# A change to a kernel

A Trainium2 kernel in raw Bass. Each change is traced through the code before it is run; then its result is given, and at the end why.

## The inputs

From the reference program:

~~~python
D_MODEL = 1024
BATCH = 1
SEQ = 256
DEPTH = 2
GRID_W = 64
CTX_LEN = 256
N_HEADS = D_MODEL // 128
HEAD_DIM = 64
V_DIM = 2 * HEAD_DIM
QK_WIDTH = N_HEADS * 2 * HEAD_DIM
V_WIDTH = N_HEADS * V_DIM
F_GROUPS = 4
F_WIDTH = D_MODEL // 2
F_GROUP_DIM = F_WIDTH // F_GROUPS
IN_WIDTH = 2 * QK_WIDTH + V_WIDTH + F_WIDTH
Q_BLOCK = 128
ROPE_THETA = 10000.0
ROPE_AXIS_DIM = HEAD_DIM // 2
ROPE_HALF = ROPE_AXIS_DIM // 2
ATTN_SCALE = HEAD_DIM ** -0.5
N_EXPERTS = 16
N_GROUPS = 4
EXPERTS_PER_GROUP = N_EXPERTS // N_GROUPS
TOP_K = 2
D_EXPERT = D_MODEL // 2
EPS = 1e-6
kernel_name = "hybrid_diffattn_fourier_groupmoe_dit"
_drawn_inputs = setup_inputs
def setup_inputs(seed: int = 0) -> dict:
    key = jax.random.key(seed)
    ks = jax.random.split(key, 24)
    f32 = jnp.float32
    L, D = DEPTH, D_MODEL
    nrm = lambda k, shape, s: jax.random.normal(k, shape, f32) * s
    return {
        "x": nrm(ks[0], (BATCH, SEQ, D), 1.0),
        "c": nrm(ks[1], (BATCH, D), 1.0),
        "ctx": nrm(ks[2], (BATCH, CTX_LEN, D), 1.0),
        "c_ctx": nrm(ks[3], (D,), 1.0),
        "w_ada": nrm(ks[4], (L, D, 6 * D), 0.5 * D ** -0.5),
        "b_ada": nrm(ks[5], (L, 6 * D), 0.02),
        "g_norm1": 1.0 + nrm(ks[6], (L, D), 0.02),
        "w_in": nrm(ks[7], (L, D, IN_WIDTH), D ** -0.5),
        "lam_qk": nrm(ks[8], (L, 4, HEAD_DIM), 0.1),
        "g_subln": 1.0 + nrm(ks[9], (L, V_DIM), 0.02),
        "w_attn_out": nrm(ks[10], (L, V_WIDTH, D), V_WIDTH ** -0.5),
        "w_four_out": nrm(ks[11], (L, F_WIDTH, D), F_WIDTH ** -0.5),
        "w_gate": nrm(ks[12], (L, D, 2 * D), D ** -0.5),
        "b_gate": nrm(ks[13], (L, 2 * D), 0.02),
        "w_out": nrm(ks[14], (L, D, D), D ** -0.5),
        "g_norm2": 1.0 + nrm(ks[15], (L, D), 0.02),
        "w_router": nrm(ks[16], (D, N_EXPERTS), D ** -0.5),
        "b_router": nrm(ks[17], (N_EXPERTS,), 0.01),
        "w_e_gate": nrm(ks[18], (L, N_EXPERTS, D, D_EXPERT), D ** -0.5),
        "w_e_up": nrm(ks[19], (L, N_EXPERTS, D, D_EXPERT), D ** -0.5),
        "w_e_down": nrm(ks[20], (L, N_EXPERTS, D_EXPERT, D), D_EXPERT ** -0.5),
        "g_final": 1.0 + nrm(ks[21], (D,), 0.02),
    }
def setup_inputs(seed=0):
    import zlib
    import numpy as np
    out = dict(_drawn_inputs(seed))
    spreads = {}
    factors = {'g_norm1': 4.028, 'lam_qk': 3.019, 'g_subln': 3.098, 'b_gate': 4.179, 'g_final': 2.75}
    for name, (base, spread) in spreads.items():
        noise = np.random.default_rng([zlib.crc32(name.encode()), seed]).standard_normal(out[name].shape)
        drawn = base * np.exp(spread * noise) if base else spread * noise
        out[name] = __import__('jax').numpy.asarray(drawn.astype(out[name].dtype))
    for name, factor in factors.items():
        out[name] = (out[name] * factor).astype(out[name].dtype)
    return out
~~~

## The kernel

This version passes the check below. Parts that the changes do not touch are left out, as marked.

~~~python
import math
from contextlib import ExitStack
import numpy as np
import concourse.bass as bass
from concourse import mybir
F32 = mybir.dt.float32
F32R = mybir.dt.float32r
I32 = mybir.dt.int32
U32 = mybir.dt.uint32
ACT = mybir.ActivationFunctionType
ALU = mybir.AluOpType
AX = mybir.AxisListType
P = 128
D = 1024
KT = D // P
T = 512
SEQ = 256
DEPTH = 2
HEADS = 8
HD = 64
FW = D // 2
FG = FW // P
NE = 16
DE = D // 2
KE = DE // P
EPS = 1e-6
ATT_SCALE = HD ** -0.5
BIG = 3.0e38
CK = 2
CW = 512
RAW = 8
SPL = 4
AG = 6 * D // CW
AC = 256
AROWS = 32
C0 = 30
CPAD = 62
AB = 4
WS = 4
BANKS = 7
EXP_CHUNKS = 12
CAP = (128, 80)
FAR = 1024
V_BADA, V_G1, V_G2, V_BG, V_SUB, V_GF, V_C = 0, 48, 56, 64, 80, 81, 89
V_ROWS = 105
C_ID, C_ONE, C_TRI = 0, 128, 256
C_RC, C_RS = 384, 640
C_CD = 896
C_CL, C_SL = 1152, 1664
C_KG, C_KE = 2176, 2180
C_IOTA, C_TOK = 2196, 2324
C_ROW = 2332
C_COLS = 2333
# ... lines 54 to 67 left out
    a = 2 * np.pi * np.outer(p, p) / P
    t[:, C_CD:C_CD + P] = np.cos(a) / np.sqrt(P)
    t[:, C_CD + P:C_CD + 2 * P] = np.sin(a) / np.sqrt(P)
    for k in range(2):
        b = 2 * np.pi * np.outer(k * P + p, tok) / SEQ
        t[:, C_CL + k * SEQ:C_CL + (k + 1) * SEQ] = np.cos(b) / np.sqrt(SEQ)
        t[:, C_SL + k * SEQ:C_SL + (k + 1) * SEQ] = -np.sin(b) / np.sqrt(SEQ)
    t[:, C_KG:C_KG + 4] = 4 - np.arange(4)
    t[:, C_KE:C_KE + NE] = NE - np.arange(NE)
    t[:, C_IOTA:C_IOTA + P] = p[None, :]
    for k in range(4):
        t[:, C_TOK + 2 * k:C_TOK + 2 * k + 2] = (k * P + p - FAR)[:, None]
    t[:, C_ROW] = p
    return t.astype(np.float32)
def steps_of(layer):
    return ([("F", 0), ("GF", 0), ("GF", 1), ("WF", 0)] + [("QK", g) for g in range(4)]
            + [("V", 0), ("V", 1), ("GA", 0), ("GA", 1), ("WA", 0), ("WA", 1), ("WO", 0), ("WO", 1)])
def stream_of(layer):
    return [(s, ch) for s in steps_of(layer) for ch in range(4)]
ADA_GROUPS = [(0, g) for g in range(4)] + [(0, g) for g in range(4, AG)] + [(1, g) for g in range(AG)]
ADA_PARTS = (4, AG, 2 * AG)
ADA_AT = {}
for _b in range(4, 2 * AG):
    ADA_AT[((_b - 4) * 12 + 7) // 5] = _b
def build(nc, x, c, ctx_tok, c_ctx, w_ada, b_ada, g_norm1, w_in, lam_qk, g_subln, w_attn_out,
          w_four_out, w_gate, b_gate, w_out, g_norm2, w_router, b_router, w_e_gate, w_e_up,
          w_e_down, g_final, consts, out):
    es = ExitStack()
    base = -(-nc.sbuf_base // 64) * 64
    at = [base]
    def place(nbytes):
        o = at[0]
        at[0] += -(-nbytes // 32) * 32
        assert at[0] <= nc.sbuf_usable_end, (at[0], nc.sbuf_usable_end)
        return o
    def view(name, shape, dt, offset):
        return nc.alloc_sbuf_tensor_at(name, shape, dt, offset=offset)
    KB = 1024
    o_raw, o_hi, o_lo = place(RAW * 4 * KB), place(SPL * 4 * KB), place(SPL * 4 * KB)
    raw = view("w_raw", [P, RAW, CK, CW], F32, o_raw)
    whi4 = view("w_hi", [P, SPL, CK, CW], F32R, o_hi)
    wlo4 = view("w_lo", [P, SPL, CK, CW], F32R, o_lo)
    cst = view("cst", [P, C_COLS], F32, place(C_COLS * 4))
    rX, rH, rQ, rV, rG = place(16 * KB), place(32 * KB), place(32 * KB), place(16 * KB), place(32 * KB)
    X = view("x_feat", [P, KT, T], F32, rX)
    E = view("att_e", [P, 2, 2, T], F32, rX)
    A = view("att_a", [P, 2, T], F32, rX + 8 * KB)
    AT = view("att_at", [P, 2, T], F32, rX + 12 * KB)
    Hhi = view("h_hi", [P, KT, T], F32R, rH)
    Hlo = view("h_lo", [P, KT, T], F32R, rH + 16 * KB)
    O = view("o_tok", [P, 4, HEADS, P], F32, rH)
# ... lines 119 to 122 left out
    QK = view("qk", [P, 2 * HEADS, T], F32, rQ)
# ... lines 124 to 139 left out
    V = view("v_tok", [P, 4, D], F32, rV)
    FT = view("f_feat", [P, FG, T], F32, rV)
# ... lines 142 to 149 left out
    G = view("g_four", [P, KT, T], F32, rG)
    GA = view("g_attn", [P, KT, T], F32, rG + 16 * KB)
    Y = view("dft_y", [P, 2, FG, 2, 2 * P], F32, rG + 16 * KB)
# ... lines 153 to 161 left out
    def small(name, shape, dt=F32):
        return view(name, shape, dt, place(int(np.prod(shape[1:])) * 4))
# ... lines 164 to 184 left out
    arec = small("arec", [P, 4, 2])
# ... lines 186 to 191 left out
    def passing(name, shape, dt=F32):
        o = r_at[0]
        r_at[0] += -(-int(np.prod(shape[1:])) * 4 // 32) * 32
        return view(name, shape, dt, o)
# ... lines 196 to 227 left out
    ps = es.enter_context(nc.psum_tensor("ps", [P, 8, 512], F32))
    ROWS = 2 * T + 4 * P
    xkeep = nc.dram_tensor("xkeep", (P, KT * T), F32).ap()
    hbuf = nc.dram_tensor("hbuf", (T, D), F32).ap()
    hsort = nc.dram_tensor("hsort", (ROWS, D), F32).ap()
    ybuf = nc.dram_tensor("ybuf", (ROWS, D), F32).ap()
    def sem(name):
        return es.enter_context(nc.semaphore(name))
    def per_layer(*names):
        return [[sem(f"{name}_{i}") for i in range(DEPTH)] for name in names]
# ... lines 238 to 245 left out
    cond_sig, cond_ready = sem("cond_sig"), sem("cond_ready")
    ada_rows, ada_used = sem("ada_rows"), sem("ada_used")
    mod_a, mod_b = sem("mod_a"), sem("mod_b")
    n_sq, n_squ, n_xn, n_hf, n_hi, n_lo = (sem(f"n_{k}") for k in ("sq", "squ", "xn", "hf", "hi", "lo"))
    norms = {"n1_0": 0, "n2_0": 1, "n1_1": 2, "n2_1": 3}
    x_kept, x_back, roped, z_hi = per_layer("x_kept", "x_back", "roped", "z_hi")
    lam_in, lam_s, lam_e = sem("lam_in"), sem("lam_s"), sem("lam_e")
    a_s, a_neg, a_exp, a_comb, a_tr, a_trc, a_pv, a_oc = (
        sem(f"a_{k}") for k in ("s", "neg", "exp", "comb", "tr", "trc", "pv", "oc"))
    o_ss, o_std, o_nrm, ot_h, ot_l, m_f, m_h, m_l = per_layer(
# ... lines 256 to 270 left out
    tiles = [[0, 1, 2, 3], [2, 3]]
    items = [[(h, q) for h in range(HEADS) for q in tiles[i]] for i in range(DEPTH)]
    first_item = [0, len(items[0])]
    keys = lambda q: SEQ if q < 2 else T
    def w_chunk(w, k0, n0):
        return w[k0 * P:(k0 + CK) * P, n0:n0 + CW].rearrange("(k p) n -> p k n", p=P)
    def chunk_of(i, s, ch):
        kind = s[0]
        if kind == "WF":
            return w_chunk(w_four_out[i], CK * (ch % 2), CW * (ch // 2))
        w, n0 = {"F": (w_in[i], 3 * D), "GF": (w_gate[i], D), "QK": (w_in[i], 0), "V": (w_in[i], 2 * D),
                 "GA": (w_gate[i], 0), "WA": (w_attn_out[i], 0), "WO": (w_out[i], 0)}[kind]
        return w_chunk(w, CK * ch, n0 + CW * s[1])
    mix0, exp0 = [], []
    n = 0
    for i in range(DEPTH):
        mix0.append(n)
        n += len(stream_of(i))
        exp0.append(n)
        n += NE * EXP_CHUNKS
    assert all(v % RAW == 0 for v in exp0)
    place_of = [{sc: mix0[i] + n for n, sc in enumerate(stream_of(i))} for i in range(DEPTH)]
    ADA_TURN = {("V", 0): 1, ("WA", 1): 2}
    ada_part_of = lambda b: next(p_ for p_, e_ in enumerate(ADA_PARTS) if b < e_)
    ada_ends = {e_ - 1: p_ for p_, e_ in enumerate(ADA_PARTS)}
    turn_at = {place_of[0][(s, 0)]: p_ for s, p_ in ADA_TURN.items()}
    for n, b in ADA_AT.items():
        assert n < place_of[0][(("WA", 0), 0)]
        assert b not in ada_ends or n < place_of[0][({v: k for k, v in ADA_TURN.items()}[ada_ends[b]], 0)]
    plan, owner = {}, []
    def add_tile(key, by):
        plan[key] = len(owner)
        owner.append(by)
    dft = [[(s, g) for s in range(i, 2) for g in range(FG)] for i in range(DEPTH)]
    for k in range(KT):
        add_tile(("x0", k), "act" if k % 2 else "dve")
    add_tile(("vec", 0), "dve")
    for i in range(DEPTH):
        add_tile((i, "n1"), "act")
        if i == 0:
            add_tile(("ada", 0), "dve")
            add_tile(("vec", 1), "dve")
        for s in steps_of(i):
            if i == 0 and s in ADA_TURN:
                add_tile(("ada", ADA_TURN[s]), "dve")
            if s == ("GF", 0):
                for sg_ in dft[i]:
                    add_tile((i, "Y") + sg_, "act")
            if s == ("GF", 1):
                for sg_ in dft[i]:
                    add_tile((i, "Z") + sg_, "dve")
            if s == ("WA", 0):
                for h in range(HEADS):
                    add_tile((i, "OT", h), "act")
            if s == ("WO", 1):
                add_tile((i, "n2"), "act")
            for t in range(8 if s[0] == "WF" else 4):
                add_tile((i, s[0], s[1], t), "dve" if s[0] in ("WF", "WA", "WO") else "act")
        add_tile((i, "log"), "act")
        add_tile((i, "aff"), "dve")
# ... lines 331 to 336 left out
        for k in range(KT):
            if i == 0:
                add_tile((i, "yT", k), "dve")
            else:
                add_tile(("last", k), "act" if k % 2 else "dve")
    finish = {key: plan[(key[0], "WO", 1, 3)] + 0.5 if key[1:] == ("n2",) else t for key, t in plan.items()}
    done_at, signals = {}, 0
    for key in sorted(plan, key=finish.get):
        i = key[0]
        if key[1:] and key[1] in ("F", "GF", "WF", "QK", "V", "GA", "WA", "WO") and key[3] % 4 == 3:
            last = 3 if key[1] != "WF" else 1 + 2 * (key[3] // 4)
            done_at[key] = (w_used, place_of[i][(key[1:3], last)] + 1)
        else:
            signals += 1
            done_at[key] = (tile_done, signals)
    def bank(key):
        return ps[:, plan[key] % BANKS, :]
    def emptied(t):
        by = owner[t]
        return (free_act if by == "act" else free_dve), sum(1 for o in owner[:t + 1] if o == by)
    def take_tile(eng, key):
        t = plan[key]
        if t >= BANKS:
            s, v = emptied(t - BANKS)
            eng.wait_ge(s, v)
    def wait_tile(eng, key):
        eng.wait_ge(*done_at[key])
    def wait_emptied(eng, key):
        eng.wait_ge(*emptied(plan[key]))
    def wait_all_emptied(eng, key):
        for by, s_ in (("act", free_act), ("dve", free_dve)):
            eng.wait_ge(s_, sum(1 for o in owner[:plan[key] + 1] if o == by))
    def scaled(n, it, per):
        return n if it is None else n + it * per
    def slot(n):
        return n % WS if n < exp0[0] else n % RAW
    def raw_value(n, it, per):
        if n < exp0[0]:
            return 16 * (n // WS + 1)
        before = exp0[0] // WS if slot(n) < WS else 2 * AG * 4 // AB
        v = 16 * (before + (n - exp0[0]) // RAW + 1)
        return v if it is None else v + it * (16 * (per // RAW))
    def load(sp, n, src, it=None, per=0):
        if n >= exp0[0] and n < exp0[0] + RAW and slot(n) >= WS:
            sp.wait_ge(ada_used, 2 * AG * 4)
        elif it is not None or n >= WS:
            sp.wait_ge(lo_ready, scaled(n - (WS if n < exp0[0] + WS else RAW) + 1, it, per))
        sp.dma_start(raw[:, slot(n), :, :], src).then_inc(raw_in[slot(n)], 16)
    def load_ada(sp, b):
        layer, g = ADA_GROUPS[b]
        for ch in range(4):
            m = 4 * b + ch
            if m >= AB:
                sp.wait_ge(ada_used, m - AB + 1)
            sp.dma_start(raw[:, WS + m % AB, :, :], w_chunk(w_ada[layer], CK * ch, CW * g)).then_inc(raw_in[WS + m % AB], 16)
    def in_experts(n):
        return any(exp0[i] <= n < exp0[i] + NE * EXP_CHUNKS for i in range(DEPTH))
    def ring(n):
        return 2 * SPL if in_experts(n) else SPL
    def whi(n):
        r = n % ring(n)
        return (whi4 if r < SPL else whi8)[:, r % SPL, :, :]
    def wlo(n):
        r = n % ring(n)
        return (wlo4 if r < SPL else wlo8)[:, r % SPL, :, :]
    def split_hi(act, n, it=None, per=0):
        act.wait_ge(raw_in[slot(n)], raw_value(n, it, per))
        if it is not None or n >= SPL:
            act.wait_ge(w_used, scaled(n - ring(n) + 1, it, per))
        act.activation(whi(n), raw[:, slot(n), :, :], ACT.Copy).then_inc(hi_ready, 1)
    def split_lo(dve, n, it=None, per=0):
        dve.wait_ge(hi_ready, scaled(n + 1, it, per))
        dve.tensor_tensor(wlo(n), raw[:, slot(n), :, :], whi(n).bitcast(F32), ALU.subtract).then_inc(lo_ready, 1)
    def product(pe, acc, sh, sl, mh, ml, first, last):
        pe.matmul(acc, sh, mh, start=first, stop=False, skip_group_check=True)
        pe.matmul(acc, sh, ml, start=False, stop=False, skip_group_check=True)
        return pe.matmul(acc, sl, mh, start=False, stop=last, skip_group_check=True)
    def turned(t, cap):
        return t[:, :, :].rearrange("p (b k) t -> p b k t", k=4)[:, :, :, 0:cap]
    def turned_ps(b0, nb, cap):
        return ps[:, b0:b0 + nb, 0:4 * cap].rearrange("p b (k t) -> p b k t", k=4)
    def spread(ap, shape):
        return ap.to_broadcast(shape)
    def load_vectors(eng, i):
        rows = [(V_C, c[0], 8), (V_C + 8, c_ctx, 8), (V_BADA, b_ada[i], 48), (V_G1, g_norm1[i], 8),
                (V_G2, g_norm2[i], 8), (V_BG, b_gate[i], 16), (V_SUB, g_subln[i], 1), (V_GF, g_final, 8)]
        for r, src, k in rows:
            eng.dma_start((vrow, vrow1)[i][r:r + k, :], src.rearrange("(k p) -> k p", p=P)).then_inc(vec_in[i], 16)
    block = es.enter_context(nc.Block())
    @block.sync
    def _(sp):
        sp.dma_start(cst[:, 0:C_TRI], consts[:, 0:C_TRI]).then_inc(cst_in, 16)
        for s_, src in enumerate((ctx_tok, x)):
            sp.dma_start(tok0[:, 2 * s_:2 * s_ + 2, :], src[0].rearrange("(t p) n -> p t n", p=P)).then_inc(tok_in, 16)
        load_vectors(sp, 0)
        first4 = stream_of(0)[:WS]
        for n, (s, ch) in enumerate(first4):
            load(sp, n, chunk_of(0, s, ch))
        for b in range(4):
            load_ada(sp, b)
        sp.dma_start(cst[:, C_TRI:], consts[:, C_TRI:]).then_inc(cst2_in, 16)
        load_ada(sp, 4)
        ada_loads = {n + WS - 1: b + 1 for n, b in ADA_AT.items() if b + 1 < 2 * AG}
        for i in range(DEPTH):
            if i:
                sp.wait_ge(y_in[3], 32 * i)
            for n, (s, ch) in enumerate(stream_of(i)):
                if i == 0 and n < WS:
                    continue
                load(sp, mix0[i] + n, chunk_of(i, s, ch))
                if i == 0 and n in ada_loads:
                    load_ada(sp, ada_loads[n])
            nb = exp0[i]
            def weights(n, w, e, it=None):
                for ch in range(4):
                    if w is w_e_down:
                        src = w[i, e, ch * P:(ch + 1) * P, :].rearrange("p (h n) -> p h n", h=2)
                    else:
                        src = w[i, e, CK * ch * P:CK * (ch + 1) * P, :].rearrange("(p k) n -> p k n", k=CK)
                    load(sp, n + ch, src, it, 24)
            for e in range(2):
                weights(nb + 8 * e, w_e_gate, e)
                weights(nb + 8 * e + 4, w_e_up, e)
            with sp.Fori(0, NE // 2 - 1) as it:
                for j in range(2):
                    weights(nb + 16 + 12 * j, w_e_down, 2 * it + j, it)
                    weights(nb + 20 + 12 * j, w_e_gate, 2 * it + j + 2, it)
                    weights(nb + 24 + 12 * j, w_e_up, 2 * it + j + 2, it)
            for e in (NE - 2, NE - 1):
                weights(nb + EXP_CHUNKS * NE - 4 * (NE - e), w_e_down, e)
            sp.wait_ge(rt_loc[i], 1)
            over = sp.value_load(most[0:1, 0:1], min_val=0, max_val=T)
            nt = len(tiles[i])
            with sp.If(over > CAP[i]):
# ... lines 471 to 492 left out
    def _(pool):
# ... lines 494 to 505 left out
        for i in range(DEPTH):
# ... lines 507 to 509 left out
            pool.wait_ge(x_kept[i], 16)
            pool.wait_ge(a_oc, first_item[i] + len(items[i]))
            pool.dma_start(X[:, :, :].rearrange("p k t -> p (k t)"), xkeep).then_inc(x_back[i], 16)
            cap = CAP[i]
            pool.sem_inc(y_free[i], 2)
            def fetch(e):
                if e >= 2:
                    pool.wait_ge(e_xt, NE * i + e - 1)
                pool.indirect_dma_start(xg[0:cap, e % 2, :], None, hbuf,
                                        bass.IndirectOffsetOnAxis(ap=ids[0:cap, e:e + 1], axis=0),
                                        bounds_check=T - 1, oob_is_err=False).then_inc(e_in[e % 2], 16)
            def store(e):
                pool.wait_ge(e_ya, NE * i + e + 1)
                pool.wait_ge(e_yd, NE * i + e + 1)
                if e:
                    pool.wait_ge(e_out[i][(e - 1) % 2], 16 * ((e + 1) // 2))
                    pool.sem_inc(y_free[i], 1)
                pool.indirect_dma_start(ybuf, bass.IndirectOffsetOnAxis(ap=row_of[0:cap, e:e + 1], axis=0),
                                        ytile[0:cap, e % 2, :], None,
                                        bounds_check=ROWS - 1, oob_is_err=False).then_inc(e_out[i][e % 2], 16)
# ... lines 530 to 560 left out
    def _(pe):
        def turn_vectors(i, src):
            take_tile(pe, ("vec", i))
            pe.wait_ge(vec_in[i], 16 * 8)
            pe.transpose(bank(("vec", i))[:, 0:V_ROWS], src[0:V_ROWS, :], ident[0:V_ROWS, 0:V_ROWS]).then_inc(tile_done, 1)
# ... lines 566 to 572 left out
        turn_vectors(0, vrow)
        def ada_chunk(b, ch):
            layer, g = ADA_GROUPS[b]
            part = ada_part_of(b)
            m_ = 4 * b + ch
            first = ch == 0 and b == (0, *ADA_PARTS)[part]
            last = ch == 3 and b in ada_ends
            if first and part:
                pe.wait_ge(ada_rows, part)
            pe.wait_ge(raw_in[WS + m_ % AB], 16 * (m_ // AB + 1))
            for k in range(CK):
                at_g = cond[:, CK * ch + k, C0 - 2 * g:C0 - 2 * g + AROWS]
                for half in range(2):
                    r0 = AROWS * (2 * k + half)
                    m = pe.matmul(ps[r0:r0 + AROWS, 7, 0:AC], at_g, raw[:, WS + m_ % AB, k, half * AC:(half + 1) * AC],
                                  start=first, stop=last, skip_group_check=True)
            m.then_inc(ada_used, 1)
        def ada_turn(part):
            take_tile(pe, ("ada", part))
            pe.wait_ge(ada_rows, part + 1)
            for ct in range(2):
                m = pe.transpose(bank(("ada", part))[:, ct * P:(ct + 1) * P], ada_row[part][:, ct * P:(ct + 1) * P], ident)
            m.then_inc(tile_done, 1)
        def norm_sum(name, key, c0, ks=range(KT)):
            o = KT * norms[name]
            if ks[0] == 0:
                take_tile(pe, key)
            for k in ks:
                pe.wait_ge(n_sq, o + k + 1)
                m = pe.matmul(bank(key)[:, c0:T], ones, sq[:, k % 2, c0:T], start=k == 0, stop=k == KT - 1)
                m.then_inc(n_squ if k < KT - 1 else tile_done, 1)
        def by_weights(n, ch, keys_, c0, moving, chunks):
            pe.wait_ge(lo_ready, n + 1)
            for k in range(CK):
                kt = CK * ch + k
                for ct in range(4):
# ... lines 609 to 611 left out
                    m = product(pe, bank(keys_[ct])[:, c0:T], whi(n)[:, k, wcol], wlo(n)[:, k, wcol],
                                moving[0][:, kt, c0:T], moving[1][:, kt, c0:T], kt == 0, kt == CK * chunks - 1)
                    if kt == CK * chunks - 1 and ct < 3:
                        m.then_inc(tile_done, 1)
            m.then_inc(w_used, 1)
        def by_tokens(n, ch, keys_):
            pe.wait_ge(lo_ready, n + 1)
            for k in range(CK):
                kt = CK * ch + k
                for t in range(4):
# ... lines 622 to 624 left out
                    m = product(pe, bank(keys_[t])[:, :], Hhi[:, kt, tc], Hlo[:, kt, tc], whi(n)[:, k, :], wlo(n)[:, k, :],
                                kt == 0, kt == KT - 1)
                    if kt == KT - 1 and t < 3:
                        m.then_inc(tile_done, 1)
            m.then_inc(w_used, 1)
        def dft_channels(i):
            for s, g in dft[i]:
                key = (i, "Y", s, g)
                take_tile(pe, key)
                wait_emptied(pe, (i, "F", 0, g))
                for t in range(2):
                    c0 = s * SEQ + t * P
                    m = pe.matmul(bank(key)[:, t * 2 * P:(t + 1) * 2 * P], FT[:, g, c0:c0 + P], cs(C_CD, 2 * P),
                                  start=True, stop=True, skip_group_check=True)
                m.then_inc(tile_done, 1)
        def dft_tokens(i):
            for s, g in dft[i]:
                key = (i, "Z", s, g)
                take_tile(pe, key)
                wait_emptied(pe, (i, "Y", s, g))
                for t in range(2):
                    pe.matmul(bank(key)[:, 0:SEQ], Y[:, s, g, t, 0:P], cs(C_CL + t * SEQ, SEQ), start=t == 0, stop=False)
                    m = pe.matmul(bank(key)[:, 0:SEQ], Y[:, s, g, t, P:2 * P], cs(C_SL + t * SEQ, SEQ), start=False,
                                  stop=t == 1)
                m.then_inc(tile_done, 1)
        def attention(i):
            wait_all_emptied(pe, (i, "GA", 1, 3))
            pe.wait_ge(roped[i], 2 * HEADS)
            pe.wait_ge(ada_rows, 3)
            its, f = items[i], first_item[i]
            for j in range(len(its) + 3):
                if j < len(its):
                    h, q = its[j]
                    if j >= 2:
                        pe.wait_ge(a_exp, 2 * (f + j - 1))
                    for m_ in range(2):
                        d = slice(m_ * HD, (m_ + 1) * HD)
                        m = pe.matmul(ps[:, 2 * (j % 2) + m_, 0:keys(q)], QK[d, h, q * P:(q + 1) * P],
                                      QK[d, HEADS + h, 0:keys(q)], start=True, stop=True)
                    m.then_inc(a_s, 1)
                t = j - 2
                if 0 <= t < len(its):
                    h, q = its[t]
                    pe.wait_ge(a_comb, f + t + 1)
                    if t >= 2:
                        pe.wait_ge(a_trc, f + t - 1)
                    for k in range(keys(q) // P):
                        m = pe.transpose(ps[:, 4 + t % 2, k * P:(k + 1) * P], A[:, t % 2, k * P:(k + 1) * P], ident)
                    m.then_inc(a_tr, 1)
                t = j - 3
                if t >= 0:
                    h, q = its[t]
                    pe.wait_ge(a_trc, f + t + 1)
                    if t >= 2:
                        pe.wait_ge(a_oc, f + t - 1)
                    nk = keys(q) // P
                    for k in range(nk):
                        m = pe.matmul(ps[:, 6 + t % 2, 0:P], AT[:, t % 2, k * P:(k + 1) * P],
                                      V[:, k, h * P:(h + 1) * P], start=k == 0, stop=k == nk - 1, skip_group_check=True)
                    m.then_inc(a_pv, 1)
            for h in range(HEADS):
                pe.wait_ge(o_nrm[i], h + 1)
                take_tile(pe, (i, "OT", h))
                for q in tiles[i]:
                    m = pe.transpose(bank((i, "OT", h))[:, q * P:(q + 1) * P], O[:, q, h, :], ident)
                m.then_inc(tile_done, 1)
        pe.wait_ge(filled, 3)
        pe.wait_ge(cond_ready, 1)
        for n in range(16):
            if n < KT:
                norm_sum("n1_0", (0, "n1"), 0, [n])
            ada_chunk(n // 4, n % 4)
        ada_turn(0)
        turn_vectors(1, vrow1)
        for i in range(DEPTH):
            c0 = col0[i]
            if i:
                norm_sum(f"n1_{i}", (i, "n1"), 0)
            else:
                pe.wait_ge(cst2_in, 16)
            for (s, ch), n in place_of[i].items():
                kind = s[0]
                if (s, ch) == (("GF", 0), 0):
# ... lines 708 to 710 left out
                if (s, ch) == (("WO", 1), 3):
                    norm_sum(f"n2_{i}", (i, "n2"), c0, range(4))
                if i == 0 and n in turn_at:
                    ada_turn(turn_at[n])
                if kind == "WF":
# ... lines 716 to 718 left out
                elif kind == "V":
                    by_tokens(n, ch, [(i, "V", s[1], t) for t in range(4)])
                elif kind == "WA":
                    if (s[1], ch) == (0, 0):
                        attention(i)
                    if s[1] == 0:
                        pe.wait_ge(ot_l[i], CK * (ch + 1))
                    by_weights(n, ch, [(i, "WA", s[1], t) for t in range(4)], c0, (OThi, OTlo), 4)
                elif kind == "WO":
                    if s[1] == 0:
                        pe.wait_ge(m_l[i], CK * (ch + 1))
                    by_weights(n, ch, [(i, "WO", s[1], t) for t in range(4)], c0, (Hhi, Hlo), 4)
                else:
                    if kind == "F":
                        pe.wait_ge(n_lo, KT * i + CK * (ch + 1))
                    by_weights(n, ch, [(i, kind, s[1], t) for t in range(4)], 0 if kind == "QK" and s[1] >= 2 else c0,
                               (Hhi, Hlo), 4)
                if i == 0 and n in ADA_AT:
                    for ch_ in range(4):
                        ada_chunk(ADA_AT[n], ch_)
            norm_sum(f"n2_{i}", (i, "n2"), c0, range(4, KT))
            pe.wait_ge(small_in, 32)
# ... lines 741 to 779 left out
            def turn_tokens(e, j):
                pe.wait_ge(e_in[j], (8 * cb + 16) + (e - j) * 8)
                pe.wait_ge(e_xl, cb + e)
                for k in range(KT):
                    d0 = (k // CK) * CK * P + k % CK
                    m = pe.transpose(ps[:, 4 + k // 4, (k % 4) * cap:(k % 4 + 1) * cap],
                                     xg[0:cap, j, d0:d0 + CK * P - 1:CK], ident[0:cap, 0:cap])
                m.then_inc(e_xt, 1)
            def into_hidden(n, e, m_, it=None):
                if m_ == 0:
                    pe.wait_ge(e_xl, cb + e + 1)
# ... lines 791 to 800 left out
            def turn_hidden(e):
                pe.wait_ge(e_he, cb + e + 1)
                for k in range(KE):
                    m = pe.transpose(ps[:, 6, k * cap:(k + 1) * cap], he[0:cap, k * P:(k + 1) * P], ident[0:cap, 0:cap])
                m.then_inc(e_ht, 1)
            def down(n, e, it=None):
                pe.wait_ge(e_hl, cb + e + 1)
                pe.wait_ge(e_ya, cb + e)
                pe.wait_ge(e_yd, cb + e)
                for ch in range(4):
                    pe.wait_ge(lo_ready, scaled(n + ch + 1, it, 24))
                    for half in range(2):
                        m = product(pe, ps[0:cap, 2 + half, :], hehi[:, ch, 0:cap], helo[:, ch, 0:cap], whi(n + ch)[:, half, :],
                                    wlo(n + ch)[:, half, :], ch == 0, ch == KE - 1)
                    m.then_inc(w_used, 1)
# ... lines 816 to 883 left out
    def _(act):
        act.wait_ge(filled, 3)
        norm_tile = {"n1_0": (0, "n1"), "n2_0": (0, "n2"), "n1_1": (1, "n1"), "n2_1": (1, "n2")}
        def warm(func):
            act.activation(warmed[:, :], epst[:, :], func)
        def norm_squares(name, c0, ready, ks=range(KT)):
            o = KT * norms[name]
            if ks[0] == 0:
                warm(ACT.Sqrt)
            for k in ks:
                wait_emptied(act, ready(k))
                if k >= 2:
                    act.wait_ge(n_squ, o - norms[name] + k - 1)
                act.activation(sq[:, k % 2, c0:T], X[:, k, c0:T], ACT.Square).then_inc(n_sq, 1)
        def norm_rms(name, c0):
            key = norm_tile[name]
            wait_tile(act, key)
            act.activation(std[:, c0:T], bank(key)[:, c0:T], ACT.Sqrt, bias=epst[:, 0:1], scale=1.0 / D).then_inc(free_act, 1)
        def norm_apply(name, c0, scale, bias, split):
            o, os = KT * norms[name], KT * (norms[name] // 2)
            for k in range(KT):
                act.wait_ge(n_xn, o + k + 1)
                if split and k >= 2:
                    act.wait_ge(n_lo, os + k - 1)
                dst = hf[:, k % 2] if split else h2T[:, k]
# ... lines 909 to 912 left out
                if split:
                    act.wait_ge(n_hf, o + k + 1)
                    act.activation(Hhi[:, k, :], hf[:, k % 2, :], ACT.Copy).then_inc(n_hi, 1)
        def empty_ada(part):
            act.wait_ge(ada_used, 4 * ADA_PARTS[part])
            act.activation(ada_row[part][:, :], ps[:, 7, 0:AC], ACT.Copy).then_inc(ada_rows, 1)
        def empty_step(i, s):
            c0, kind = col0[i], s[0]
            if kind in ("WF", "WO"):
                return
            for t in range(4):
                key = (i, kind, s[1], t)
                b = 4 * s[1] + t
                if kind == "WA":
                    act.wait_ge(m_f[i], b + 1)
                    act.activation(Hhi[:, b, c0:T], G[:, b, c0:T], ACT.Copy).then_inc(m_h[i], 1)
# ... lines 929 to 932 left out
                elif kind == "QK":
                    cc = 0 if s[1] >= 2 else c0
                    if i == 0 and b == 0:
                        act.wait_ge(pad_out, 16 * (ROWS // P - T // P))
                    m = act.activation(QK[:, b, cc:T], bank(key)[:, cc:T], ACT.Copy)
                elif kind == "V":
                    m = act.activation(V[:, t, s[1] * CW:(s[1] + 1) * CW], bank(key)[:, :], ACT.Copy)
                else:
                    off = V_BG + (0 if kind == "GA" else 8) + b
                    if kind == "GA" and b == 0:
                        act.wait_ge(roped[i], 2 * HEADS)
                    m = act.activation((GA if kind == "GA" else G)[:, b, c0:T], bank(key)[:, c0:T], ACT.Sigmoid,
                                       bias=vec[i][:, off:off + 1])
                m.then_inc(free_act, 1)
        def attention(i):
            warm(ACT.Exp)
            act.wait_ge(x_kept[i], 16)
            its = items[i]
            for j in range(len(its) + 4):
                if j == len(its):
                    warm(ACT.Sqrt)
                if j < len(its):
                    q, b = its[j][1], j % 2
                    act.wait_ge(a_neg, first_item[i] + j + 1)
                    if j >= 2:
                        act.wait_ge(a_comb, first_item[i] + j - 1)
                    for m_ in range(2):
                        act.activation(E[:, b, m_, 0:keys(q)], ps[:, 2 * b + m_, 0:keys(q)], ACT.Exp,
                                       bias=aneg[:, b, m_:m_ + 1], scale=ATT_SCALE,
                                       accum_out=asum[:, b, m_:m_ + 1]).then_inc(a_exp, 1)
                t = j - 2
                if 0 <= t < len(its):
                    q, b = its[t][1], t % 2
                    act.wait_ge(a_tr, first_item[i] + t + 1)
                    if t >= 2:
                        act.wait_ge(a_pv, first_item[i] + t - 1)
                    act.activation(AT[:, b, 0:keys(q)], ps[:, 4 + b, 0:keys(q)], ACT.Copy).then_inc(a_trc, 1)
                t = j - 4
                if t >= 0:
                    h, q = its[t]
                    c = (q - tiles[i][0]) * HEADS + h
                    act.wait_ge(a_oc, first_item[i] + t + 1)
                    if t >= 4:
                        act.wait_ge(o_ss[i], t - 3)
                    act.activation(osq[:, t % 4, :], O[:, q, h, :], ACT.Square, accum_out=oss[:, c:c + 1]).then_inc(o_ss[i], 1)
            act.wait_ge(o_ss[i], len(its))
            no = len(tiles[i]) * HEADS
            act.activation(ostd[:, 0:no], oss[:, 0:no], ACT.Sqrt, bias=epst[:, 0:1], scale=1.0 / P).then_inc(o_std[i], 1)
            for h in range(HEADS):
                key = (i, "OT", h)
                wait_tile(act, key)
                if h >= 2:
                    act.wait_ge(ot_l[i], h - 1)
                act.activation(ot32[:, h % 2, col0[i]:T], bank(key)[:, col0[i]:T], ACT.Identity,
                               scale=gsub[:, 0:1]).then_inc(free_act, 1)
                wait_emptied(act, key)
                act.activation(OThi[:, h, col0[i]:T], ot32[:, h % 2, col0[i]:T], ACT.Copy).then_inc(ot_h[i], 1)
        def dft_channels(i):
            for s, g in dft[i]:
                key = (i, "Y", s, g)
                wait_tile(act, key)
                act.activation(Y[:, s, g, :, :].rearrange("p t n -> p (t n)"), bank(key), ACT.Copy).then_inc(free_act, 1)
        def dft_tokens(i):
            for s, g in dft[i]:
                key = (i, "Z", s, g)
                wait_tile(act, key)
                act.activation(Zhi[:, g, s * SEQ:(s + 1) * SEQ], bank(key)[:, 0:SEQ], ACT.Copy).then_inc(z_hi[i], 1)
# ... lines 1000 to 1006 left out
        for ch in range(4):
            split_hi(act, ch)
        act.wait_ge(lam_s, 1)
        act.activation(lexp[:, :], lsum[:, :], ACT.Exp).then_inc(lam_e, 1)
        empty_ada(0)
        act.wait_ge(cst2_in, 16)
        act.activation(tokr[:, :, :].rearrange("p t u -> p (t u)"), cs(C_TOK, 8), ACT.Copy)
        for i in range(DEPTH):
# ... lines 1015 to 1023 left out
            norm_apply(f"n1_{i}", 0, lambda k, s: sc1[i][:, k, s:s + 1], lambda k, s: mod[i][:, k, s:s + 1], True)
            at_chunk = {n: sc for sc, n in place_of[i].items()}
            for n in range(n0 + 4, exp0[i] + SPL):
                s, ch = at_chunk.get(n - SPL, (None, 0))
                if ch == 3:
                    empty_step(i, s)
                if i == 0 and ADA_AT.get(n - SPL) in ada_ends:
                    empty_ada(ada_ends[ADA_AT[n - SPL]])
                if n - 3 == place_of[i][(("GF", 0), 0)]:
                    dft_channels(i)
                if n - 3 == place_of[i][(("GF", 1), 0)]:
                    dft_tokens(i)
                if n - SPL == place_of[i][(("WA", 0), 0)]:
                    attention(i)
                if n < exp0[i]:
                    split_hi(act, n)
                if n == place_of[i][(("WO", 1), 3)]:
                    norm_squares(f"n2_{i}", col0[i], lambda k: (i, "WO", 0, k), range(4))
            norm_squares(f"n2_{i}", col0[i], lambda k: (i, "WO", k // 4, k % 4), range(4, KT))
# ... lines 1043 to 1057 left out
            def tokens_hi(e):
                act.wait_ge(e_xt, cb + e + 1)
                act.activation(turned(xhi, cap), turned_ps(4, 2, cap), ACT.Copy).then_inc(e_xh, 1)
            def splits(n, count, it=None):
                for ch in range(count):
                    split_hi(act, n + ch, it, 24)
            def gated(n, e, it=None, first=False):
                if not first:
                    act.wait_ge(e_he, cb + e)
                act.wait_ge(w_used, scaled(n, it, 24))
                act.activation(sg[0:cap, :], ps[0:cap, 0, :], ACT.Silu).then_inc(e_sig, 1)
            def hidden_hi(e):
                act.wait_ge(e_ht, cb + e + 1)
                act.activation(turned(hehi, cap), turned_ps(6, 1, cap), ACT.Copy).then_inc(e_hh, 1)
            def result(n, e, j, it=None):
                act.wait_ge(w_used, scaled(n, it, 24))
                act.wait_ge(y_free[i], e + 1)
                act.activation(ytile[0:cap, j, 0:CW], ps[0:cap, 2, :], ACT.Copy).then_inc(e_ya, 1)
            act.wait_ge(w_used, nb)
            splits(nb, 4)
# ... lines 1078 to 1109 left out
            with act.If(over > CAP[i]):
                with act.Fori(0, NE * len(tiles[i])) as r:
                    act.wait_ge(f_pe[i], r * 4 + 2)
                    act.activation(sg[:, :], ps[:, 0, :], ACT.Sigmoid).then_inc(f_act[i], 1)
                    act.wait_ge(f_dve[i], r * 5 + 5)
        warm(ACT.Sqrt)
# ... lines 1116 to 1124 left out
    def _(dve):
        chain = [0]
        def link(ins):
            chain[0] += 1
            ins.then_inc(dve_chain, 1)
            dve.wait_ge(dve_chain, chain[0])
        def stt(o, a, s, b, op0, op1):
            return dve.scalar_tensor_tensor(out=o, in0=a, scalar=s, in1=b, op0=op0, op1=op1)
        def norm_inverse(name, c0):
            key = {"n1_0": (0, "n1"), "n2_0": (0, "n2"), "n1_1": (1, "n1"), "n2_1": (1, "n2")}[name]
            wait_emptied(dve, key)
            link(dve.reciprocal(rinv[:, c0:T], std[:, c0:T]))
        def norm(name, c0, split):
            o, os = KT * norms[name], KT * (norms[name] // 2)
            for k in range(KT + 1):
                if k < KT:
                    if k >= 2:
                        dve.wait_ge(n_hf, o + k - 1)
                    dve.tensor_tensor(xn[:, k % 2, c0:T], X[:, k, c0:T], rinv[:, c0:T], ALU.mult).then_inc(n_xn, 1)
                if split and k >= 1:
                    dve.wait_ge(n_hi, os + k)
                    dve.tensor_tensor(Hlo[:, k - 1, :], hf[:, (k - 1) % 2, :], Hhi[:, k - 1, :].bitcast(F32),
                                      ALU.subtract).then_inc(n_lo, 1)
# ... lines 1148 to 1167 left out
        def empty_step(i, s, half=1):
# ... lines 1169 to 1179 left out
            elif kind == "WF":
                for t in range(4 * half, 4 * half + 4):
# ... lines 1182 to 1184 left out
                    dve.tensor_tensor(G[:, t, c0:T], bank(key)[:, c0:T], G[:, t, c0:T], ALU.mult).then_inc(free_dve, 1)
            elif kind == "WA":
                for t in range(4):
                    b, key = 4 * s[1] + t, (i, "WA", s[1], t)
                    wait_tile(dve, key)
                    ga = GA[:, b, c0:T]
# ... lines 1191 to 1208 left out
        def attention(i):
            link(dve.tensor_scalar(gsub[:, :], vec[i][:, V_SUB:V_SUB + 1], 1.0 - lam_init[i], None, ALU.mult))
            its = items[i]
            for j in range(len(its) + 3):
                if j < len(its):
                    q, b = its[j][1], j % 2
                    dve.wait_ge(a_s, first_item[i] + j + 1)
                    link(dve.tensor_reduce(amax[:, b, :], ps[:, 2 * b:2 * b + 2, 0:keys(q)], AX.X, ALU.max))
                    dve.tensor_scalar(aneg[:, b, :], amax[:, b, :], -ATT_SCALE, None, ALU.mult).then_inc(a_neg, 1)
                if 1 <= j <= len(its):
                    q, b = its[j - 1][1], (j - 1) % 2
                    dve.wait_ge(a_exp, 2 * first_item[i] + 2 * j)
                    r4 = (j - 1) % 4
                    link(dve.reciprocal(arec[:, r4, :], asum[:, b, :]))
                    link(stt(arec1[:, b:b + 1], arec[:, r4, 1:2], nlam[:, i:i + 1], asum[:, b, 0:1], ALU.mult, ALU.mult))
                    e0, e1 = E[:, b, 0, 0:keys(q)], E[:, b, 1, 0:keys(q)]
                    if j >= 3:
                        dve.wait_ge(a_tr, first_item[i] + j - 2)
                    stt(A[:, b, 0:keys(q)], e1, arec1[:, b:b + 1], e0, ALU.mult, ALU.add).then_inc(a_comb, 1)
                t = j - 3
                if t >= 0:
                    h, q = its[t]
                    dve.wait_ge(a_pv, first_item[i] + t + 1)
                    dve.tensor_scalar(O[:, q, h, :], ps[:, 6 + t % 2, 0:P], arec[:, t % 4, 0:1], None,
                                      ALU.mult).then_inc(a_oc, 1)
            tl, c0 = tiles[i], col0[i]
            no = len(tl) * HEADS
            by_head = orin[:, 0:no].rearrange("p (q h) -> p q h", h=HEADS)
            dve.wait_ge(o_std[i], 1)
            link(dve.reciprocal(orin[:, 0:no], ostd[:, 0:no]))
            for h in range(HEADS + 2):
                if h < HEADS:
                    oh = O[:, tl[0]:, h, :]
                    dve.tensor_tensor(oh, oh, spread(by_head[:, :, h].unsqueeze(2), [P, len(tl), P]),
                                      ALU.mult).then_inc(o_nrm[i], 1)
                if h >= 2:
                    dve.wait_ge(ot_h[i], h - 1)
                    dve.tensor_tensor(OTlo[:, h - 2, c0:T], ot32[:, h % 2, c0:T], OThi[:, h - 2, c0:T].bitcast(F32),
                                      ALU.subtract).then_inc(ot_l[i], 1)
        def dft_tokens(i):
            for m_, (s, g) in enumerate(dft[i]):
                key = (i, "Z", s, g)
                cols = slice(s * SEQ, (s + 1) * SEQ)
                dve.wait_ge(z_hi[i], m_ + 1)
                dve.tensor_tensor(Zlo[:, g, cols], bank(key)[:, 0:SEQ], Zhi[:, g, cols].bitcast(F32),
                                  ALU.subtract).then_inc(free_dve, 1)
        def route(i):
# ... lines 1256 to 1261 left out
            def first_max(src, n_, keys_, work, onehot):
                link(dve.tensor_reduce(v(tm), v(src), AX.X, ALU.max))
                link(dve.tensor_tensor(v(work), v(src), row(tm, n_), ALU.is_equal))
                link(dve.tensor_tensor(v(work), v(work), spread(keys_, [P, nt, n_]), ALU.mult))
                link(dve.tensor_reduce(v(tm), v(work), AX.X, ALU.max))
                link(dve.tensor_tensor(v(onehot), v(work), row(tm, n_), ALU.is_equal))
# ... lines 1268 to 1273 left out
            dve.tensor_scalar(asg[:, 4, :], sel[:, 3, :], 0.0, None, ALU.mult)
            for m_, (a_, b_) in enumerate([(0, 1), (0, 2), (0, 3), (1, 2), (1, 3), (2, 3)]):
                ins = dve.tensor_tensor(v(pr)[:, :, :, m_], s4[:, :, :, a_], s4[:, :, :, b_], ALU.add)
            link(ins)
            link(dve.tensor_reduce(v(gsc), v(pr), AX.X, ALU.max))
# ... lines 1279 to 1338 left out
        def empty_vectors(i):
            wait_tile(dve, ("vec", i))
            dve.tensor_copy(vec[i][:, :], bank(("vec", i))[:, 0:V_ROWS]).then_inc(free_dve, 1)
# ... lines 1342 to 1351 left out
        for ch in range(4):
# ... lines 1353 to 1362 left out
        for i in range(DEPTH):
# ... lines 1364 to 1392 left out
            def tokens_lo(e):
                dve.wait_ge(e_xh, cb + e + 1)
                dve.tensor_tensor(turned(xlo, cap), turned_ps(4, 2, cap), turned(xhi, cap).bitcast(F32), ALU.subtract).then_inc(e_xl, 1)
            def splits(n, count, it=None):
                for ch in range(count):
                    split_lo(dve, n + ch, it, 24)
            def hidden(n, e, it=None):
                dve.wait_ge(w_used, scaled(n, it, 24))
                dve.wait_ge(e_sig, cb + e + 1)
                dve.tensor_tensor(he[0:cap, :], ps[0:cap, 1, :], sg[0:cap, :], ALU.mult).then_inc(e_he, 1)
            def hidden_lo(e):
                dve.wait_ge(e_hh, cb + e + 1)
                dve.tensor_tensor(turned(helo, cap), turned_ps(6, 1, cap), turned(hehi, cap).bitcast(F32), ALU.subtract).then_inc(e_hl, 1)
            def result(n, e, j, it=None):
                dve.wait_ge(w_used, scaled(n, it, 24))
                dve.wait_ge(y_free[i], e + 1)
                dve.tensor_copy(ytile[0:cap, j, CW:D], ps[0:cap, 3, :]).then_inc(e_yd, 1)
            tokens_lo(0)
            splits(nb + 4, 3)
# ... lines 1412 to 1441 left out
            with dve.If(over > CAP[i]):
                with dve.Fori(0, NE * len(tiles[i])) as r:
                    dve.wait_ge(f_pe[i], r * 4 + 1)
                    dve.tensor_copy(xT32[:, :, :].rearrange("p k t -> p (k t)"),
                                    ps[:, 4:6, :].rearrange("p b n -> p (b n)")).then_inc(f_dve[i], 1)
                    dve.wait_ge(f_act[i], r + 1)
                    dve.tensor_tensor(gu[:, :], ps[:, 0, :], sg[:, :], ALU.mult).then_inc(f_dve[i], 1)
                    dve.wait_ge(f_dve[i], r * 5 + 2)
                    dve.tensor_tensor(he[:, :], ps[:, 1, :], gu[:, :], ALU.mult).then_inc(f_dve[i], 1)
                    dve.wait_ge(f_pe[i], r * 4 + 3)
                    dve.tensor_copy(hT32[:, :, :].rearrange("p k t -> p (k t)"), ps[:, 6, :]).then_inc(f_dve[i], 1)
                    dve.wait_ge(f_pe[i], r * 4 + 4)
                    dve.tensor_copy(ytile[:, 0, :], ps[:, 2:4, :].rearrange("p b n -> p (b n)")).then_inc(f_dve[i], 1)
            if i == DEPTH - 1:
                continue
# ... lines 1457 to 1480 left out
_INS = ["x", "c", "ctx", "c_ctx", "w_ada", "b_ada", "g_norm1", "w_in", "lam_qk", "g_subln", "w_attn_out",
        "w_four_out", "w_gate", "b_gate", "w_out", "g_norm2", "w_router", "b_router", "w_e_gate", "w_e_up",
        "w_e_down", "g_final"]
def kernel(**inputs):
# ... lines 1485 to 1488 left out
    for name in _INS:
        a = np.ascontiguousarray(inputs[name])
        arrays[f"in_{name}"] = a
        args.append(nc.dram_tensor(f"in_{name}", a.shape, mybir.dt.from_np(a.dtype), kind="ExternalInput").ap())
    arrays["in_consts"] = constants()
    args.append(nc.dram_tensor("in_consts", (P, C_COLS), F32, kind="ExternalInput").ap())
    o = nc.dram_tensor("out_x", (1, SEQ, D), F32, kind="ExternalOutput").ap()
# ... lines 1496 to 1499 left out
~~~

## The check

Each version is built for the chip and then run in the instruction-level simulator with its race detector on. The run must end, and the outputs must be finite and agree with the reference within bounds. A version can fail by a data race, a semaphore race, a deadlock, NaN or inf, wrong values, a read of memory that it has not written, or a refusal by the build. The simulator fills memory that was never written with NaN and refuses most reads of bytes that still belong to an earlier tile.

## Change 1, to the kernel above

~~~diff
--- before.py
+++ after.py
@@ -86,9 +86,7 @@
     return [(s, ch) for s in steps_of(layer) for ch in range(4)]
 ADA_GROUPS = [(0, g) for g in range(4)] + [(0, g) for g in range(4, AG)] + [(1, g) for g in range(AG)]
 ADA_PARTS = (4, AG, 2 * AG)
-ADA_AT = {}
-for _b in range(4, 2 * AG):
-    ADA_AT[((_b - 4) * 12 + 7) // 5] = _b
+ADA_AT = {3 * (b - 3): b for b in range(4, AG)}
 def build(nc, x, c, ctx_tok, c_ctx, w_ada, b_ada, g_norm1, w_in, lam_qk, g_subln, w_attn_out,
           w_four_out, w_gate, b_gate, w_out, g_norm2, w_router, b_router, w_e_gate, w_e_up,
           w_e_down, g_final, consts, out):
@@ -295,8 +293,8 @@
     ada_ends = {e_ - 1: p_ for p_, e_ in enumerate(ADA_PARTS)}
     turn_at = {place_of[0][(s, 0)]: p_ for s, p_ in ADA_TURN.items()}
     for n, b in ADA_AT.items():
-        assert n < place_of[0][(("WA", 0), 0)]
-        assert b not in ada_ends or n < place_of[0][({v: k for k, v in ADA_TURN.items()}[ada_ends[b]], 0)]
+        assert n < place_of[0][(("V", 0), 0)]
+    ada_late = range(4 * AG, 8 * AG)
     plan, owner = {}, []
     def add_tile(key, by):
         plan[key] = len(owner)
@@ -436,7 +434,7 @@
             load_ada(sp, b)
         sp.dma_start(cst[:, C_TRI:], consts[:, C_TRI:]).then_inc(cst2_in, 16)
         load_ada(sp, 4)
-        ada_loads = {n + WS - 1: b + 1 for n, b in ADA_AT.items() if b + 1 < 2 * AG}
+        ada_loads = {n + WS - 1: b + 1 for n, b in ADA_AT.items() if b + 1 < AG}
         for i in range(DEPTH):
             if i:
                 sp.wait_ge(y_in[3], 32 * i)
@@ -446,6 +444,9 @@
                 load(sp, mix0[i] + n, chunk_of(i, s, ch))
                 if i == 0 and n in ada_loads:
                     load_ada(sp, ada_loads[n])
+                if i == 0 and (s, ch) == (("WA", 1), 3):
+                    for b in range(AG, 2 * AG):
+                        load_ada(sp, b)
             nb = exp0[i]
             def weights(n, w, e, it=None):
                 for ch in range(4):
@@ -650,8 +651,11 @@
         def attention(i):
             wait_all_emptied(pe, (i, "GA", 1, 3))
             pe.wait_ge(roped[i], 2 * HEADS)
-            pe.wait_ge(ada_rows, 3)
             its, f = items[i], first_item[i]
+            def ada_fill(a, b):
+                if i == 0:
+                    for m_ in ada_late[len(ada_late) * a // (2 * len(its)):len(ada_late) * b // (2 * len(its))]:
+                        ada_chunk(m_ // 4, m_ % 4)
             for j in range(len(its) + 3):
                 if j < len(its):
                     h, q = its[j]
@@ -662,6 +666,7 @@
                         m = pe.matmul(ps[:, 2 * (j % 2) + m_, 0:keys(q)], QK[d, h, q * P:(q + 1) * P],
                                       QK[d, HEADS + h, 0:keys(q)], start=True, stop=True)
                     m.then_inc(a_s, 1)
+                    ada_fill(2 * j, 2 * j + 1)
                 t = j - 2
                 if 0 <= t < len(its):
                     h, q = its[t]
@@ -671,15 +676,17 @@
                     for k in range(keys(q) // P):
                         m = pe.transpose(ps[:, 4 + t % 2, k * P:(k + 1) * P], A[:, t % 2, k * P:(k + 1) * P], ident)
                     m.then_inc(a_tr, 1)
+                if j < len(its):
+                    ada_fill(2 * j + 1, 2 * j + 2)
                 t = j - 3
                 if t >= 0:
                     h, q = its[t]
                     pe.wait_ge(a_trc, f + t + 1)
-                    if t >= 2:
-                        pe.wait_ge(a_oc, f + t - 1)
+                    if t >= 1:
+                        pe.wait_ge(a_oc, f + t)
                     nk = keys(q) // P
                     for k in range(nk):
-                        m = pe.matmul(ps[:, 6 + t % 2, 0:P], AT[:, t % 2, k * P:(k + 1) * P],
+                        m = pe.matmul(ps[:, 6, 0:P], AT[:, t % 2, k * P:(k + 1) * P],
                                       V[:, k, h * P:(h + 1) * P], start=k == 0, stop=k == nk - 1, skip_group_check=True)
                     m.then_inc(a_pv, 1)
             for h in range(HEADS):
@@ -975,6 +982,8 @@
                     if t >= 4:
                         act.wait_ge(o_ss[i], t - 3)
                     act.activation(osq[:, t % 4, :], O[:, q, h, :], ACT.Square, accum_out=oss[:, c:c + 1]).then_inc(o_ss[i], 1)
+            if i == 0:
+                empty_ada(2)
             act.wait_ge(o_ss[i], len(its))
             no = len(tiles[i]) * HEADS
             act.activation(ostd[:, 0:no], oss[:, 0:no], ACT.Sqrt, bias=epst[:, 0:1], scale=1.0 / P).then_inc(o_std[i], 1)
@@ -1229,7 +1238,7 @@
                 if t >= 0:
                     h, q = its[t]
                     dve.wait_ge(a_pv, first_item[i] + t + 1)
-                    dve.tensor_scalar(O[:, q, h, :], ps[:, 6 + t % 2, 0:P], arec[:, t % 4, 0:1], None,
+                    dve.tensor_scalar(O[:, q, h, :], ps[:, 6, 0:P], arec[:, t % 4, 0:1], None,
                                       ALU.mult).then_inc(a_oc, 1)
             tl, c0 = tiles[i], col0[i]
             no = len(tl) * HEADS
~~~

### Trace

1. The hunks in the diff's order.
   - `ADA_AT` becomes {3:4, 6:5, ..., 24:11}. The asserts change, and `ada_late = range(48, 96)` is new.
   - SP: `ada_loads` is limited to b < 12. Groups 12 to 23 load after the load of ("WA",1),3, through raw slots 4 to 7, `raw_in` and `ada_used`.
   - PE attention: the wait `ada_rows, 3` goes. `ada_fill` writes bank 7 at two points per item.
   - PE attention: PV uses bank 6 only, with `a_oc` waited at f + t for t >= 1.
   - ACT attention: `empty_ada(2)` comes after the loop when i == 0.
   - DVE: O is read from bank 6.

2. Stream numbers of layer 0: F 0-3, GF 4-11, WF 12-15, QK 16-31, V 32-39, GA 40-47, WA 48-55, WO 56-63. The largest `ADA_AT` key is 24 < 32, so the assert holds. `turn_at` gives part 1 at n=32 and part 2 at n=52.

3. Early loads. `ada_loads` is {6:5, 9:6, ..., 24:11}.
   - At n=6, SP loads chunk 6, then m=20..23, waiting for `ada_used` 17..20. PE supplies those after its n=3 product, whose weights are already loaded.
   - In the last trip, at n=24, m=44..47 waits for 41..44. These come from b=10 at PE n=21.
   - b=11 is consumed after n=24. Each load needs only earlier PE work.

4. Emptying part 1. ACT at n=28 finds `ADA_AT.get(24)` = 11, which is in `ada_ends`, and waits `ada_used` 48. PE reaches that after chunk 24. ACT has by then issued the splits up to 27, so PE is fed. `ada_turn(1)` at n=32 waits `ada_rows` 2. A `get` that returns None is not in the dict.

5. Can SP reach the late loads while PE sits in attention? Load 55 waits `lo_ready` >= 55-4+1 = 52, which is split_lo of chunk 51.
   - ACT: attention is entered when n-4 == 48, so n=52. `split_hi(51)` is issued at n=51 and waits `w_used` 48, which PE raises at the end of GA, before attention.
   - DVE: its main loop is left out, so the place of `split_lo(51)` against its attention call cannot be read. If it came after, `lo_ready` would stay at 51 and the first `ada_chunk(12, 0)` would hang. ACT's loop puts 51 before. Nothing printed shows a different lag on DVE, and nothing printed proves the same one. This stays as doubt.

6. Late ring, assuming load 55 issues.
   - m=48..51 waits `ada_used` 45..48, all met. PE waits `raw_in[4]` >= 16*(48//4+1) = 208. Slot 4 had 12 earlier loads (m=0,4,..,44), and the 13th gives 208.
   - Middle: m=72 waits 69, and PE waits 16*19 = 304 on slot 4.
   - Last: m=95 waits 92.
   - SP waits only on PE's fills here, and PE waits only on loads already permitted. Chunks 52 to 55 are loaded beforehand. Chunk 56 comes after m=95, by which time PE has moved on towards WA.

7. Coverage of `ada_fill`. The length is 48 and 2*len(its) is 64.
   - j=0 gives [0:0] and [0:1], so m=48 is at the second point.
   - j=16 gives [24:24] and [24:25], so m=72 is there.
   - j=31 gives [46:47] and [47:48], so it ends with m=95.
   - Each chunk occurs once, in order. Layer 1 skips through `i == 0`.

8. Accumulation in bank 7. `first` holds for b=12, ch=0, since (0,4,12,24)[2] = 12. PE there waits `ada_rows` 2, so ACT's copy of part 1 has completed. The four matmuls go to rows 0, 32, 64 and 96. The Trainium skill's PSUM page says a start flag clears the bits of one bank for the quadrants written, so starts in banks 0 to 6 do not touch bank 7, and each quadrant is cleared once. `last` holds at b=23, ch=3.

9. Removed wait `ada_rows, 3`. It protected bank 7 from PV, which PV no longer uses. Does another attention access depend on it? Scores use banks 0-3, transposes 4-5, PV 6, all covered by `wait_all_emptied` up to GA. `BANKS` = 7 keeps tiles out of bank 7. The remaining pair, fills against `empty_ada(2)`, is ordered by `ada_used` 96.

10. PV with one bank.
    - t=0: bank 6, previous tile emptied.
    - t=1 waits `a_oc` f+1, DVE's read of item 0.
    - t=31 waits f+31.
    - Is there a cycle? PE at j=t+3 needs DVE's oc of t-1, done in DVE's trip t+2. That trip needs `a_s` of item t+2 (PE trip t+2), `a_exp` of t+1, `a_tr` of t-1 (PE trip t+1) and `a_pv` of t-1 (PE trip t+2). All precede. For t=31, DVE's trip 33 handles item 30. No cycle appears.
    - PE's write and DVE's read of bank 6 are strictly alternated by `a_pv` and `a_oc`.

11. Next user of bank 6 after attention. PE waits `o_nrm`. DVE issues that after waiting `o_std`, which ACT reaches only after `a_oc` for every item. The last read, now in bank 6, is therefore complete before an OT tile can land there. AT parity is unchanged: its reuse waits `a_pv`.

12. `empty_ada(2)`. It follows ACT's 36 trips. PE's fills all sit at j <= 31, before the last `a_pv`, so 96 arrives. It raises `ada_rows` to 3, and `ada_turn(2)` at PE n=52 follows attention, so no cycle arises. With key 47 gone from `ADA_AT`, no second `empty_ada(2)` happens.

13. Later sharing of the ring. Expert loads into slots 4 to 7 wait `ada_used` 96, and `raw_value` uses 2*12*4//4 = 24 earlier fills per slot. The totals are still 24.

14. Are the bytes of `cond` still there during attention? Its placement is in lines left out.
    - Attention's printed regions are rX (E, A, AT: 8+4+4 = 16 KB) and O in rH. Before the change `cond` was read from the first `ada_chunk` until n=47, a span in which X was needed until its copy and Hhi/Hlo were in use, so it cannot lie in those.
    - `osq`, `amax`, `asum` and the like are unseen; overlap with them cannot be shown.
    - `ada_row[2]` was already kept through attention, since its turn came at n=52.

15. Forecast. No fault follows from the printed lines. The riskiest new access is the bank 7 fill during attention, closed by PV moving to bank 6 and by the `ada_rows` 2 / `ada_used` 96 pair. The single-bank PV is closed by `a_oc` at f + t. What remains open is DVE's unseen place for `split_lo(51)` (a hang) and the unseen placement of `cond`. A pass is the likelier result.

Verdict before the run: it passes the check (chance of passing: 83 in 100).

### Result

The version passed the check. It also gave the right result on a Trainium2 chip.

## Why change 1 passed

A near version failed with a data race:

~~~text
PsumBankConflict: PSUM bank conflict (core 0): PE WRITE(ps) and the earlier DVE READ(ps) both use PSUM bank 6, partitions 0-31, and nothing orders them: the earlier instruction is DVE instruction #192 and engine PE is only synchronized with DVE instructions through #191.
[cut]
~~~

From that version to this one:

~~~diff
--- before.py
+++ after.py
@@ -683,9 +683,9 @@
                     h, q = its[t]
                     pe.wait_ge(a_trc, f + t + 1)
-                    if t >= 2:
-                        pe.wait_ge(a_oc, f + t - 1)
+                    if t >= 1:
+                        pe.wait_ge(a_oc, f + t)
                     nk = keys(q) // P
                     for k in range(nk):
-                        m = pe.matmul(ps[:, 6, (t % 2) * P:(t % 2 + 1) * P], AT[:, t % 2, k * P:(k + 1) * P],
+                        m = pe.matmul(ps[:, 6, 0:P], AT[:, t % 2, k * P:(k + 1) * P],
                                       V[:, k, h * P:(h + 1) * P], start=k == 0, stop=k == nk - 1, skip_group_check=True)
                     m.then_inc(a_pv, 1)
@@ -1239,5 +1239,5 @@
                     h, q = its[t]
                     dve.wait_ge(a_pv, first_item[i] + t + 1)
-                    dve.tensor_scalar(O[:, q, h, :], ps[:, 6, (t % 2) * P:(t % 2 + 1) * P], arec[:, t % 4, 0:1], None,
+                    dve.tensor_scalar(O[:, q, h, :], ps[:, 6, 0:P], arec[:, t % 4, 0:1], None,
                                       ALU.mult).then_inc(a_oc, 1)
             tl, c0 = tiles[i], col0[i]
~~~

The easiest place to break was PSUM bank 6 in attention. With `ada_fill` accumulating in bank 7 during attention, PV can no longer alternate between banks 6 and 7, so every item's PV product lands in `ps[:, 6, 0:P]`. The item before it is read by DVE from the same bank.

The line that keeps this right is `pe.wait_ge(a_oc, f + t)` under `if t >= 1`. `a_oc` reaches f + t only when DVE has finished reading item t-1, and `a_pv` orders DVE's read after PE's write.

The near version split bank 6 into two column halves and waited only for f + t - 1, from t = 2. That covers the read of item t-2. Its message matches: PE writes bank 6 while DVE read #192 is unordered and PE is synchronized only through #191, one DVE instruction short. The message does not print the item, but the code fits t-1: before PV of item t, PE has waited for `a_comb` at f + t + 2, and the DVE instruction that raises it is directly followed by the read of item t-1.

The rule comes from the message and agrees with the Trainium skill's PSUM page: two engines on one bank and 32-partition quadrant collide even at disjoint columns. The wait differs as well as the columns. The near version on a chip: not run.

In the kernel before the change, `6 + t % 2` put neighbouring items in different banks, so f + t - 1 was enough.

The trace in hindsight. Step 10 decided it: one bank, a wait for f + t, strict alternation by `a_pv` and `a_oc`, and no cycle, since PE's trip t+3 needs only DVE's trip t+2. Step 9 correctly tied the removed `ada_rows, 3` wait to bank 7, and step 8 kept the fills' accumulation apart.

Recounted: slot 4 reaches 208 at m=48, and the fills run from m=48 to m=95.

Steps 5 and 14 rested on left-out lines. The result settles both doubts for this run: the late loads did issue, so `split_lo(51)` did not leave the ring hanging, and the bytes of `cond` were still good during attention.

To carry over. When a change moves double-buffered PSUM output into one bank, recount the reader's semaphore so that each write waits for the immediately preceding read. Splitting the bank by columns does not separate two engines.
